# A change to a kernel

A Trainium2 kernel in Tile. Each change is traced through the code before it is run; then its result is given, and at the end why.

## The inputs

From the reference program:

~~~python
D_MODEL = 1024
BATCH = 1
SEQ = 512
DEPTH = 1
MEM_LEN = 256
HG_HEADS = 4
HG_KEY_DIM = 128
HG_VAL_DIM = 128
HG_CHUNK = 64
HG_QK = HG_HEADS * HG_KEY_DIM
HG_V = HG_HEADS * HG_VAL_DIM
SB_HEADS = 8
SB_HEAD_DIM = 64
SB_W = SB_HEADS * SB_HEAD_DIM
SB_BLOCK = 128
XA_HEADS = 4
XA_HEAD_DIM = D_MODEL // XA_HEADS
XA_W = XA_HEADS * XA_HEAD_DIM
N_GROUPS = 4
EXPERTS_PER_GROUP = 4
N_EXPERTS = N_GROUPS * EXPERTS_PER_GROUP
TOP_K_INNER = 2
EXPERT_FF = 512
IN_SPLITS = (HG_QK, HG_QK, HG_V, HG_V, SB_W, SB_W, SB_W, D_MODEL, D_MODEL)
N_IN = HG_QK * 2 + HG_V * 2 + SB_W * 3 + D_MODEL * 2
LN_EPS = 1e-5
RMS_EPS = 1e-6
DN_ALPHA = (2 * DEPTH) ** 0.25
DN_BETA = (8 * DEPTH) ** -0.25
kernel_name = "hybrid_hgrn2_stickbreaking_hmoe_deepnorm"
_drawn_inputs = setup_inputs
def setup_inputs(seed: int = 0) -> dict:
    key = jax.random.key(seed)
    ks = jax.random.split(key, 32)
    f32 = jnp.float32
    def nrm(k, shape, scale):
        return jax.random.normal(k, shape, f32) * scale
    def gain(k, shape):
        return jnp.ones(shape, f32) + 0.02 * jax.random.normal(k, shape, f32)
    return {
        "x": nrm(ks[0], (BATCH, SEQ, D_MODEL), 1.0),
        "mem": nrm(ks[1], (BATCH, MEM_LEN, D_MODEL), 1.0),
        "ln_in_g": gain(ks[2], (D_MODEL,)),
        "ln_in_b": nrm(ks[3], (D_MODEL,), 0.02),
        "w_in": nrm(ks[4], (DEPTH, D_MODEL, N_IN), D_MODEL ** -0.5),
        "hg_lb_logits": nrm(ks[5], (DEPTH + 1, HG_QK), 0.1),
        "hg_norm_g": gain(ks[6], (DEPTH, HG_VAL_DIM)),
        "w_branch_a": nrm(ks[7], (DEPTH, HG_V, D_MODEL), HG_V ** -0.5 * DN_BETA),
        "w_branch_b": nrm(ks[8], (DEPTH, SB_W, D_MODEL), SB_W ** -0.5 * DN_BETA),
        "w_mix_out": nrm(ks[9], (DEPTH, D_MODEL, D_MODEL), D_MODEL ** -0.5 * DN_BETA),
        "ln1_g": gain(ks[10], (DEPTH, D_MODEL)),
        "ln1_b": nrm(ks[11], (DEPTH, D_MODEL), 0.02),
        "xa_wq": nrm(ks[12], (DEPTH, D_MODEL, XA_W), D_MODEL ** -0.5),
        "xa_wk": nrm(ks[13], (DEPTH, D_MODEL, XA_W), D_MODEL ** -0.5),
        "xa_wv": nrm(ks[14], (DEPTH, D_MODEL, XA_W), D_MODEL ** -0.5 * DN_BETA),
        "xa_wo": nrm(ks[15], (DEPTH, XA_W, D_MODEL), XA_W ** -0.5 * DN_BETA),
        "ln2_g": gain(ks[16], (DEPTH, D_MODEL)),
        "ln2_b": nrm(ks[17], (DEPTH, D_MODEL), 0.02),
        "router_wg": nrm(ks[18], (DEPTH, D_MODEL, N_GROUPS), D_MODEL ** -0.5),
        "router_bg": nrm(ks[19], (DEPTH, N_GROUPS), 0.01),
        "router_we": nrm(ks[20], (DEPTH, D_MODEL, N_EXPERTS), D_MODEL ** -0.5),
        "router_be": nrm(ks[21], (DEPTH, N_EXPERTS), 0.01),
        "moe_w1": nrm(ks[22], (DEPTH, N_EXPERTS, D_MODEL, EXPERT_FF), D_MODEL ** -0.5),
        "moe_w3": nrm(ks[23], (DEPTH, N_EXPERTS, D_MODEL, EXPERT_FF), D_MODEL ** -0.5),
        "moe_w2": nrm(ks[24], (DEPTH, N_EXPERTS, EXPERT_FF, D_MODEL), EXPERT_FF ** -0.5 * DN_BETA),
        "ln3_g": gain(ks[25], (DEPTH, D_MODEL)),
        "ln3_b": nrm(ks[26], (DEPTH, D_MODEL), 0.02),
    }
def setup_inputs(seed=0):
    import zlib
    import numpy as np
    out = dict(_drawn_inputs(seed))
    spreads = {}
    factors = {'hg_lb_logits': 4.735,
     'hg_norm_g': 27.669,
     'router_bg': 22.019,
     'router_be': 34.094,
     'ln3_g': 21.811,
     'ln3_b': 21.869}
    for name, (base, spread) in spreads.items():
        noise = np.random.default_rng([zlib.crc32(name.encode()), seed]).standard_normal(out[name].shape)
        drawn = base * np.exp(spread * noise) if base else spread * noise
        out[name] = __import__('jax').numpy.asarray(drawn.astype(out[name].dtype))
    for name, factor in factors.items():
        out[name] = (out[name] * factor).astype(out[name].dtype)
    return out
~~~

## The kernel

This version passes the check below. Parts that the changes do not touch are left out, as marked.

~~~python
from contextlib import ExitStack
import concourse.bass as bass
import concourse.tile as tile
from concourse import mybir
from concourse._compat import with_exitstack
F32 = mybir.dt.float32
F32R = mybir.dt.float32r
BF = mybir.dt.bfloat16
I8 = mybir.dt.int8
I32 = mybir.dt.int32
AF = mybir.ActivationFunctionType
ALU = mybir.AluOpType
AX = mybir.AxisListType
P = 128
T = 512
NT = 4
D = 1024
ALPHA = 2.0 ** 0.25
WARM = 14
class Weights:
    def __init__(self, nc, ahead):
        self.nc, self.ahead = nc, ahead
        self.other = ()
# ... lines 24 to 34 stand in the diff
        self.load()
    def load(self):
        while self.raw_free and self.loaded < len(self.src):
            ap, buf = self.src[self.loaded], self.raw_free.pop(0)
            self.nc.sync.dma_start(buf.rearrange("p (k n) -> p k n", n=ap.shape[-1]), ap)
            self.raw[self.loaded] = buf
            self.loaded += 1
    def prepare(self, upto):
        while self.split <= min(upto, self.limit, len(self.src) - 1):
            j = self.split
            if not self.out_free:
                return
            hi, lo = self.own[j] = self.out_free.pop(0)
            raw = self.raw.pop(j)
            self.nc.scalar.copy(hi, raw)
            eng = self.nc.gpsimd if j in self.other else self.nc.vector
            eng.tensor_tensor(lo, raw, hi.bitcast(F32), op=ALU.subtract)
            n = self.src[j].shape[-1]
            self.parts[j] = tuple(a.rearrange("p (k n) -> p k n", n=n) for a in (hi, lo))
            self.split += 1
# ... lines 55 to 63 stand in the diff
            self.out_free.append(out)
    def keep(self, out):
        self.kept = out
        self.out_free = [o for o in self.out_free if o is not out]
@with_exitstack
def tile_kernel(ctx, tc, x, mem, ln_in_g, ln_in_b, w_in, hg_lb_logits, hg_norm_g, w_branch_a, w_branch_b,
                w_mix_out, ln1_g, ln1_b, xa_wq, xa_wk, xa_wv, xa_wo, ln2_g, ln2_b,
                router_wg, router_bg, router_we, router_be, moe_w1, moe_w3, moe_w2, ln3_g, ln3_b, out):
    nc = tc.nc
    ctx.enter_context(tc.manual_schedule())
    pp = ctx.enter_context(tc.tile_pool(name="pp", bufs=1))
    ps = ctx.enter_context(tc.tile_pool(name="ps", bufs=4, space=bass.MemoryType.PSUM))
# ... lines 76 to 78 left out
    W = Weights(nc, 2)
    def block(w, c0, nk):
        return [W.add(w[2 * q * P:(2 * q + 2) * P, c0:c0 + 512].rearrange("(k p) n -> p k n", p=P))
                for q in range(nk // 2)]
    q_i, q_f, q_q, q_g, q_qs, q_ks, q_vs = (block(w_in, c, 8) for c in (1024, 512, 0, 1536, 2048, 2560, 3072))
    q_ga = [block(w_in, c, 8) for c in (3584, 4096)]
    q_ba = [block(w_branch_a, c, 4) for c in (0, 512)]
    q_gb = [block(w_in, c, 8) for c in (4608, 5120)]
    q_bb = [block(w_branch_b, c, 4) for c in (0, 512)]
    q_mix, q_k = ([block(w, c, 8) for c in (0, 512)] for w in (w_mix_out, xa_wk))
    q_v = [block(xa_wv, 0, 8)]
# ... lines 90 to 106 stand in the diff
        return ps.tile([P, 512], F32, tag="ms", name=nc.get_next_instruction_name() + "_ms")
    def slot(i, shape, dt=F32, name=None):
        return pp.tile(shape, dt, tag=f"slot{i}", name=name)
    def work(name, shape, dt=F32, bufs=2):
        return pp.tile(shape, dt, tag=name, bufs=bufs, name=nc.get_next_instruction_name() + name)
    xres = pp.tile([P, NT, D], F32, tag="xres", name="xres")
    nc.sync.dma_start(xres[:, 0], x[0:P])
    def row_bcast(ap, n):
        return bass.AP(tensor=ap.tensor, offset=ap.offset, ap=[[0, P], [1, n]])
    gb_in = pp.tile([P, 2, D], F32, tag="gb", name="gb_in")
    for i, v in enumerate((ln_in_g, ln_in_b)):
        nc.sync.dma_start(gb_in[:, i], row_bcast(v, D))
    def load_gb(g, b):
        t = pp.tile([P, 2, D], F32, tag="gb", name=nc.get_next_instruction_name() + "gb")
        nc.gpsimd.dma_start(t[:, 0], row_bcast(g, D))
        nc.gpsimd.dma_start(t[:, 1], row_bcast(b, D))
        return t[:, 0], t[:, 1]
    raws = pp.tile([P, 4, 1024], F32, name="raws")
    def out_tile(i):
        t = pp.tile([P, 2, 1024], F32R, tag=f"out{i}", name=nc.get_next_instruction_name() + "_out")
        return t[:, 0], t[:, 1]
    outs = [out_tile(i) for i in range(4)]
    W.buffers([raws[:, i] for i in range(2)], outs)
    nc.sync.dma_start(xres[:, 1], x[P:2 * P])
    W.buffers([raws[:, i] for i in (2, 3)])
    for t in (2, 3):
        nc.sync.dma_start(xres[:, t], x[t * P:(t + 1) * P])
    ident = pp.tile([P, P], F32, name="ident")
    nc.gpsimd.memset(ident, 1.0)
    nc.gpsimd.affine_select(ident, ident, pattern=[[-1, P]], compare_op=ALU.is_equal, fill=0.0, base=0,
                            channel_multiplier=1)
    mhalf = pp.tile([P, 16], F32, name="mhalf")
    nc.gpsimd.memset(mhalf, -0.5)
    def mm3(o, lh, ll, rh, rl, start, stop):
        nc.tensor.matmul(o, lh, rh, start=start, stop=False)
        nc.tensor.matmul(o, lh, rl, start=False, stop=False)
        nc.tensor.matmul(o, ll, rh, start=False, stop=stop)
    def split(hi, lo, src):
        nc.scalar.copy(hi, src)
        nc.vector.tensor_tensor(lo, src, hi.bitcast(F32), op=ALU.subtract)
    side = []
    def tick(n=1.0):
        for s in list(side):
            s[1] -= n
            while s[1] <= 0:
                try:
                    s[1] += next(s[0]) or 1
                except StopIteration:
                    side.remove(s)
                    break
    def begin(gen, wait=0):
        side.append([gen, wait])
    def finish(gen=None):
        while side:
            tick()
# ... lines 162 to 165 left out
    def ln_stats(xt, st=None):
        if st is None:
            st = work("bnst", [P, 2, 6])
            half_stats(xt, st, 0)
        half_stats(xt, st, 1)
        mv = work("bnmv", [P, 4], bufs=4)
# ... lines 172 to 175 left out
    def normalise(xt, mv, gb):
        nc.vector.scalar_tensor_tensor(xt, xt, mv[:, 0:1], gb[0], op0=ALU.subtract, op1=ALU.mult)
# ... lines 178 to 180 left out
    def transposed(xt, hi, lo, t, nk=8, reverse=False):
        for q in range(nk // 4):
            p = msp()
            for i in range(4):
                nc.tensor.transpose(p[:, i * P:(i + 1) * P], xt[:, (4 * q + i) * P:(4 * q + i + 1) * P], ident)
# ... lines 186 to 188 left out
            split(hi[q][:, :, t * P:(t + 1) * P], lo[q][:, :, t * P:(t + 1) * P], pv)
    def piece(a, qi, qn, w, xh, xl, nk=2):
        for kk in range(nk):
            k = nk * qi + kk
            mm3(a, xh(k), xl(k), w[0][:, kk], w[1][:, kk], k == 0, k == nk * qn - 1)
    def natural(qs, xh, xl, evac, tiles=range(NT), before=None):
        accs = [acc() for t in tiles]
        for qi, j in enumerate(qs):
            if before:
                before(qi)
            w = W.get(j)
            for t, a in zip(tiles, accs):
                piece(a, qi, len(qs), w, lambda k: xh(k, t), lambda k: xl(k, t))
                if j == qs[-1]:
                    evac(t, a)
                tick()
            W.done(j)
    def natural_major(qss, xh, xl, evac, before=None):
        for t in range(NT):
            if before:
                before(t)
            for c, qs in enumerate(qss):
                a = acc()
                for qi, j in enumerate(qs):
                    piece(a, qi, len(qs), W.get(j), lambda k: xh(k, t), lambda k: xl(k, t))
                    if t == NT - 1:
                        W.done(j)
                    if j == qs[-1]:
                        evac(c, t, a)
                    tick()
    def trans(qs, xh, xl, evac, n=T):
        accs = [acc() for m in range(4)]
        for qi, j in enumerate(qs):
            wh, wl = W.get(j)
            for m, a in enumerate(accs):
                for kk in range(2):
                    k = 2 * qi + kk
                    mm3(a[:, :n], wh[:, kk, m * P:(m + 1) * P], wl[:, kk, m * P:(m + 1) * P], xh(k), xl(k), k == 0,
                        k == 2 * len(qs) - 1)
                if j == qs[-1]:
                    evac(m, a[:, :n])
                tick()
            W.done(j)
    def trans_major(qs, xh, xl, evac):
        ws = [W.get(j) for j in qs]
        for m in range(4):
            a = acc()
# ... lines 236 to 256 left out
    W.other = q_i
# ... lines 258 to 356 left out
    wx = pp.tile([P, 2, T], F32, name="wx")
# ... lines 358 to 481 left out
    QS = pp.tile([P, 2, 4, T], F32R, tag="xres", name="sbQ")
# ... lines 483 to 592 left out
    W.kept = None
    W.buffers([sbk.rearrange("p a n -> p (a n)")[:, 0:D]], [out_tile(3)])
    xres = pp.tile([P, NT, D], F32, tag="xres", name="xres1")
# ... lines 596 to 638 left out
    W.other = q_k[0][0:3:2]
# ... lines 640 to 653 left out
    def project_v(cb):
        natural(q_v[cb], lambda k, t: meTh[:, k, t * P:(t + 1) * P], lambda k, t: meTl[:, k, t * P:(t + 1) * P],
                lambda t, a: split(VX[cb][:, 0, t], VX[cb][:, 1, t], a), tiles=range(2))
# ... lines 657 to 661 left out
    def project_q(hp):
        for i in range(2):
            qT[2 * hp + i] = slot(((4, 7), (11, 12))[hp][i], [P, 2, 2, T], F32R, name=f"qX{hp}{i}")
        def ev_q(m, a):
            t = qT[2 * hp + m // 2]
            split(t[:, 0, m % 2], t[:, 1, m % 2], a)
# ... lines 668 to 670 left out
    def scores(h, tp):
        s = msp()
        for u in range(2):
            t = 2 * tp + u
            for kk in range(2):
                mm3(s[:, u * 256:(u + 1) * 256], qT[h][:, 0, kk, t * P:(t + 1) * P],
                    qT[h][:, 1, kk, t * P:(t + 1) * P], KX[h // 2][:, 0, h % 2 * 2 + kk],
                    KX[h // 2][:, 1, h % 2 * 2 + kk], kk == 0, kk == 1)
        mx = work("xamx", [P, 8], bufs=4)
        nc.vector.tensor_reduce(mx[:, 0:2], s.rearrange("p (u m) -> p u m", u=2), op=ALU.max, axis=AX.X)
        nc.vector.tensor_scalar(mx[:, 2:4], mx[:, 0:2], -1.0 / 16, None, op0=ALU.mult)
        x = ex[h, tp] = wx[:, tp]
        for u in range(2):
            us = slice(u * 256, (u + 1) * 256)
            nc.scalar.activation(x[:, us], s[:, us], AF.Exp, bias=mx[:, 2 + u:3 + u], scale=1.0 / 16,
                                 accum_out=mx[:, 4 + u:5 + u])
        nc.vector.reciprocal(mx[:, 6:8], mx[:, 4:6])
        for u in range(2):
            us = slice(u * 256, (u + 1) * 256)
            nc.vector.tensor_scalar(x[:, us], x[:, us], mx[:, 6 + u:7 + u], None, op0=ALU.mult)
    def turn(h, tp):
        if tp == 0:
            xt[h] = [msp(), msp()]
        x = ex.pop((h, tp))
        for u in range(2):
            t = 2 * tp + u
            for mc in range(2):
                nc.tensor.transpose(xt[h][mc][:, t * P:(t + 1) * P], x[:, u * 256 + mc * P:u * 256 + (mc + 1) * P],
                                    ident)
        if tp == 1:
            PT[h] = []
            for mc in range(2):
                hi = work("w2k", [P, T], F32R, bufs=5)
                lo = work("w2k", [P, T], F32R, bufs=5)
                split(hi, lo, xt[h][mc])
                PT[h].append((hi, lo))
    def attend(h, vc):
        o = msp()
        cs = slice(h % 2 * 256 + vc * P, h % 2 * 256 + (vc + 1) * P)
        for mc in range(2):
            mm3(o, VX[h // 2][:, 0, mc, cs], VX[h // 2][:, 1, mc, cs], *PT[h][mc], mc == 0, mc == 1)
        if not oX:
            oX.extend(slot(t, [P, 8, 2, P], F32R, name=f"oX{t}") for t in range(NT))
        for t in range(NT):
            nc.scalar.copy(oX[t][:, 2 * h + vc, 0], o[:, t * P:(t + 1) * P])
        for t in range(NT):
            nc.vector.tensor_tensor(oX[t][:, 2 * h + vc, 1], o[:, t * P:(t + 1) * P],
                                    oX[t][:, 2 * h + vc, 0].bitcast(F32), op=ALU.subtract)
    def ring(tags):
        for i in tags:
            r = slot(i, [P, 2, D], name=f"ring{i}")
            rings[i] = [r[:, 0], r[:, 1]]
            W.buffers(rings[i])
    rings, attended = {}, []
    def cross_start():
        for h, part in ((0, scores), (0, turn), (1, scores)):
            for tp in range(2):
                part(h, tp)
                yield 2
    def cross_rest():
        for h, part in ((0, attend), (1, turn), (2, scores), (1, attend), (2, turn), (3, scores), (2, attend),
                        (3, turn), (3, attend)):
            for i in range(2):
                part(h, i)
                yield 1.05
            if part is attend:
                attended.append(h)
            if (h, part) == (1, attend):
                ring([13])
            if (h, part) == (3, scores):
                ring((11, 12, 6))
    rw = pp.tile([P, 8, 20], F32, name="rw")
    nc.gpsimd.dma_start(rw[:, :, 0:4], router_wg[0].rearrange("(k p) n -> p k n", p=P))
    nc.gpsimd.dma_start(rw[:, :, 4:20], router_we[0].rearrange("(k p) n -> p k n", p=P))
    rbias = pp.tile([P, 20], F32, name="rbias")
    nc.gpsimd.dma_start(rbias[:, 0:4], row_bcast(router_bg, 4))
    nc.gpsimd.dma_start(rbias[:, 4:20], row_bcast(router_be, 16))
    gb_p = pp.tile([P, 2, 8], F32, name="gb_p")
    for i, v in enumerate((ln2_g, ln2_b)):
# ... lines 750 to 758 left out
    def oc(part):
        return lambda k, t: oX[t][:, k, part]
    st2 = pp.tile([P, NT, 2, 6], F32, name="st2")
    def ev_wo0(t, a):
        residual(0)(t, a)
        half_stats(xres[:, t], st2[:, t], 0)
    wgb = pp.tile([P, 8, 2, 20], F32, name="wgb")
    rcon = pp.tile([P, 2, 20], F32, name="rcon")
    wsum = []
    def route_consts():
        ones = wsum.pop()
        p = msp()
# ... lines 771 to 773 left out
        yield 1
    def before_wo(qi):
        while qi not in attended:
            tick()
        if qi == 2:
            for i in range(2):
                nc.vector.tensor_tensor(wgb[:, :, i], rw, gb_p[:, i, :, None].to_broadcast([P, 8, 20]), op=ALU.mult)
            wsum.append(work("w2k", [P, P + 40], bufs=5))
            nc.gpsimd.memset(wsum[0][:, 0:P], 1.0)
# ... lines 783 to 792 stand in the diff
    room = [s8[:, 0], rw.rearrange("p k n -> p (k n)")]
    used = [0, 0]
    def take(shape, dt=F32, where=0):
        n = 1
        for d in shape:
            n *= d
        w = n if dt != BF else n // 2
        t = room[where][:, used[where]:used[where] + w]
        used[where] += w
        t = t if dt == F32 else t.bitcast(dt)
        names = "abcde"[:len(shape)]
        if len(shape) == 1:
            return t
        return t.rearrange(f"p ({' '.join(names)}) -> p {' '.join(names)}", **{n: d for n, d in zip(names, shape)})
    slots_b = take([P], BF)
    nc.gpsimd.iota(slots_b, pattern=[[1, P]], base=1, channel_multiplier=0, allow_small_or_imprecise_dtypes=True)
    ones_b = take([P], BF)
    nc.gpsimd.memset(ones_b, 1.0)
    tri_b = take([P], BF)
# ... lines 812 to 814 left out
    place_v = take([2, NT])
# ... lines 816 to 819 left out
    x2d = tc.dram_tile([T, D], F32, name="x2d")
    NE = 16
    Mb = take([NT, NE], BF)
    m = take([2, NT, NE])
    pm = take([2, NT, NE])
    pos = take([2, NT])
    spare = room[0][:, used[0] + 64 * 2 :used[0] + 64 * 5]
    C = take([5, 2, NT, NE], BF)
    gates = take([3, 2, NT])
    logits = take([NT, 5, 4])
    rank = take([NT, 5, 4], where=1)
    gexp = take([NT, 6], where=1)
# ... lines 832 to 834 left out
    nc.gpsimd.tensor_tensor(fold, ident[:, 0:20], ident[:, 32:52], op=ALU.add)
    for g in (2, 3):
        nc.gpsimd.tensor_tensor(fold, fold, ident[:, 32 * g:32 * g + 20], op=ALU.add)
    def route_in(t, q):
        p = msp()
        for i in range(4):
            nc.tensor.transpose(p[:, i * P:(i + 1) * P], xres[:, t, (4 * q + i) * P:(4 * q + i + 1) * P], ident)
        x2T[t, q] = work("w2k", [P, 4, P], bufs=5)
        nc.scalar.copy(x2T[t, q].rearrange("p k n -> p (k n)"), p)
    def route_scores(t, q):
        if q == 0:
            rtp[t] = msp()
        for i in range(4):
            nc.tensor.matmul(rtp[t][32 * i:32 * i + 32, 0:P], wgb[:, 4 * q + i].rearrange("p a n -> p (a n)")[:, 0:32],
                             x2T[t, q][:, i], start=q == 0, stop=q == 1)
        if q == 1:
            nc.scalar.copy(turned_in, rtp[t][:, 0:P])
    def route_fold(t):
        nc.tensor.matmul(rtp[t][:, P:P + 20], turned_in, fold, start=True, stop=True)
    def route_x2(t, eng):
        normalise(xres[:, t], mvs[t], gb2)
        eng.dma_start(x2d[t * P:(t + 1) * P], xres[:, t])
    def route_base(t):
        for n in range(2):
            ns = slice(n * T, (n + 1) * T)
            z = work("w2k", [P, T], bufs=5)
            nc.scalar.mul(z, xres[:, t, ns], ALPHA)
            nc.gpsimd.dma_start(yd[t * P:(t + 1) * P, ns], z)
# ... lines 863 to 869 left out
    def route_choose(ts):
        L, R = logits[:, ts], rank[:, ts]
        n = L.shape[1]
        A = work("w2k", [P, n, 5, 4, 4], bufs=5)
# ... lines 874 to 884 left out
        for r in range(2):
            nc.vector.tensor_scalar(experts(m[:, r, ts]), R[:, :, 1:5], float(r + 1), None, op0=ALU.is_equal)
    def route_place(ts):
        p = msp()
# ... lines 889 to 897 left out
        for t in range(ts.start, ts.stop):
            oh0[t] = hgc[:, t % 3 * P:(t % 3 + 1) * P]
            nc.vector.tensor_scalar(oh0[t], slots_b, pos0[:, t:t + 1], None, op0=ALU.is_equal)
# ... lines 901 to 903 left out
                                    place_v[:, :, t, None, None].to_broadcast([P, 2, 2, NE]), op=ALU.mult)
        nc.vector.tensor_reduce(pos[:, :, ts], pm[:, :, ts], op=ALU.add, axis=AX.X)
    def one_hots():
        oh = work("w2k", [P, 2, NT, P], BF, bufs=5)
        oh_b.extend(oh[:, r] for r in range(2))
# ... lines 909 to 914 stand in the diff
    def gather0(t, q):
# ... lines 916 to 930 stand in the diff
        nc.vector.tensor_reduce(top, L[:, :, 0], op=ALU.max, axis=AX.X)
        yield 0.35
        nc.vector.tensor_tensor(tmp, L[:, :, 0], top.unsqueeze(2).to_broadcast([P, NT, 4]), op=ALU.subtract)
        yield 0.35
        d = rank[:, :, 1:5]
        nc.vector.tensor_tensor(d, experts(m[:, 1]), experts(m[:, 0]), op=ALU.subtract)
        yield 0.35
        nc.vector.tensor_tensor(d, d, L[:, :, 1:5], op=ALU.mult)
        yield 0.35
        nc.vector.tensor_reduce(gates[:, 0, 1], d, op=ALU.add, axis=AX.XY)
        yield 0.35
        nc.scalar.activation(tmp, tmp, AF.Exp)
        nc.scalar.activation(gates[:, 0, 1], gates[:, 0, 1], AF.Exp)
        nc.scalar.activation(silu_in, mhalf[:, 0:1], AF.Silu)
    def route_gates_rest():
        L, top, tmp = logits, gexp[:, :, 4], gexp[:, :, 0:4]
        nc.vector.tensor_reduce(gates[:, 0, 0], tmp, op=ALU.add, axis=AX.X)
        yield 0.35
        nc.vector.scalar_tensor_tensor(gates[:, 0, 0], gates[:, 0, 1], 1.0, gates[:, 0, 0], op0=ALU.add, op1=ALU.mult)
        yield 0.35
        nc.vector.reciprocal(gates[:, 0, 0], gates[:, 0, 0])
        yield 0.35
        nc.vector.tensor_tensor(gates[:, 0, 1], gates[:, 0, 0], gates[:, 0, 1], op=ALU.mult)
        yield 0.35
        f = lambda x: x.rearrange("p r t -> p (r t)")
        for i in range(3):
            part = gparts[:, i]
            nc.vector.tensor_copy(part, f(gates[:, i]))
            if i < 2:
                nc.vector.tensor_tensor(f(gates[:, i + 1]), f(gates[:, i]), part, op=ALU.subtract)
            nc.vector.tensor_tensor(C[:, 2 + i].rearrange("p r t e -> p (r t) e"), m.rearrange("p r t e -> p (r t) e"),
                                    part[:, :, None].to_broadcast([P, 2 * NT, NE]), op=ALU.mult)
            yield 0.35
    gparts = take([3, 2 * NT], BF)
    all_rt = [(r, t) for t in range(NT) for r in range(2)]
    def gather(e):
        nc.gpsimd.indirect_dma_start(out=gbr[:, 1], out_offset=None, in_=x2d[:, :],
                                     in_offset=bass.IndirectOffsetOnAxis(ap=gidx[:, e:e + 1], axis=0),
                                     bounds_check=T - 1, oob_is_err=False)
    mvs = {}
    def route_first(t):
        route_in(t, 0)
        yield 1
        route_scores(t, 0)
    def route_second(t):
        route_in(t, 1)
        yield 1
        route_scores(t, 1)
        route_x2(t, nc.gpsimd)
        yield 1
        route_fold(t)
        route_logits(t)
        if t > 0:
            ts = slice(t // 2 * 2, t + 1)
            route_choose(ts)
        yield 2
# ... lines 987 to 989 left out
        if t == 1:
            yield 1
            route_told(ts)
    def ev_wo(c, t, a):
        residual(1)(t, a)
# ... lines 995 to 1002 stand in the diff
    nc.gpsimd.iota(iota16, pattern=[[1, NE]], base=0, channel_multiplier=0, allow_small_or_imprecise_dtypes=True)
    blk = wgb.rearrange("p k a n -> p (k a n)")[:, 0:4 * NE * 3].rearrange("p (a e b) -> p a e b", a=4, e=NE)
    nth = take([8], where=1)
    nc.gpsimd.iota(nth, pattern=[[1, 8]], base=1, channel_multiplier=0, allow_small_or_imprecise_dtypes=True)
# ... lines 1007 to 1018 stand in the diff
    gather0(0, 1)
    route_fold(t)
    W.buffers([xres[:, 0]])
    gather0(2, 0)
    gather0(2, 1)
    normalise(xres[:, t], mvs[t], gb2)
    nc.scalar.dma_start(x2d[t * P:(t + 1) * P], xres[:, t])
    route_logits(t)
    route_choose(slice(t, t + 1))
# ... lines 1028 to 1038 stand in the diff
    nc.gpsimd.iota(bv, pattern=[[0, NE], [P, 3]], base=P, channel_multiplier=0, allow_small_or_imprecise_dtypes=True)
    f1, c1 = fl.rearrange("p a b -> p (a b)"), cum.rearrange("p a b -> p (a b)")
    def count_tokens():
# ... lines 1042 to 1047 stand in the diff
        nc.vector.tensor_reduce(cum[:, 0, 0:1], f1, op=ALU.add, axis=AX.X)
        nc.vector.tensor_copy(more[:, 8:9], cum[:, 0, 0:1])
    def list_blocks():
        nc.vector.tensor_tensor_scan(c1, f1, f1, 0.0, ALU.add, ALU.bypass)
        w, hit = (scratch[0][:, i * 512:i * 512 + 384].rearrange("p (a b) -> p a b", a=8) for i in range(2))
        nc.vector.tensor_tensor(hit, c1[:, None, :].to_broadcast([P, 8, 48]),
                                nth[:, :, None].to_broadcast([P, 8, 48]), op=ALU.is_equal)
        nc.vector.tensor_tensor(hit, hit, f1[:, None, :].to_broadcast([P, 8, 48]), op=ALU.mult)
        for i, v in enumerate((ev, bv)):
# ... lines 1057 to 1059 left out
    def more_blocks():
        n = nc.values_load(more[0:1, 8:9], min_val=0, max_val=7)
        with tc.If(n > 0):
# ... lines 1063 to 1065 left out
    def scatter(y, idx):
        nc.gpsimd.indirect_dma_start(out=yd[:, :], out_offset=bass.IndirectOffsetOnAxis(ap=idx, axis=0),
                                     in_=y, in_offset=None, bounds_check=T - 1,
                                     oob_is_err=False, compute_op=ALU.add)
    def one_block():
        nc.vector.tensor_copy(more[:, 0:1], listed[:, 0, 0:1])
        e = nc.sync.value_load(more[0:1, 0:1], min_val=0, max_val=NE - 1)
        eq = pp.tile([P, NE], F32, name="ob_eq", tag="rtL", bufs=2)
        nc.vector.tensor_scalar(eq, iota16, listed[:, 0, 0:1], None, op0=ALU.is_equal)
        xo, xoT, *g2 = scratch
        t3 = xo[:, 0:3 * NT * 2 * NE].rearrange("p (k t r e) -> p k t r e", k=3, t=NT, r=2)
        po = work("ob64", [P, 64], bufs=1)
# ... lines 1078 to 1080 left out
        nc.vector.tensor_scalar(po[:, 0:4], po[:, 0:4], listed[:, 1, 0:1], None, op0=ALU.subtract)
        cb = work("oh2", [P, NT, 5], BF, bufs=1)
# ... lines 1083 to 1090 left out
        for t in range(NT):
            nc.vector.tensor_scalar(oh[:, t], slots_b, po[:, t:t + 1], None, op0=ALU.is_equal)
        p = msp()
        for t in range(NT):
            nc.tensor.matmul(p[:, 0:5], oh[:, t], cb[:, t], start=t == 0, stop=t == NT - 1)
        ix = work("obx", [P, 1], I32, bufs=1)
        nc.vector.tensor_reduce(po[:, 8:9], p[:, 0:2], op=ALU.add, axis=AX.X)
        nc.vector.tensor_scalar(ix[:, 0:1], po[:, 8:9], 4096.0, None, op0=ALU.add)
        nc.vector.tensor_reduce(po[:, 4:5], p[:, 2:5], op=ALU.add, axis=AX.X)
        nc.gpsimd.memset(xo, 0.0)
        nc.gpsimd.indirect_dma_start(out=xo, out_offset=None, in_=x2d[:, :],
                                     in_offset=bass.IndirectOffsetOnAxis(ap=ix[:, 0:1], axis=0),
                                     bounds_check=T - 1, oob_is_err=False)
        for q in range(2):
            p = acc()
            for i in range(4):
                nc.tensor.transpose(p[:, i * P:(i + 1) * P], xo[:, (4 * q + i) * P:(4 * q + i + 1) * P], ident)
            nc.scalar.copy(xoT[:, q * 512:(q + 1) * 512], p)
        n = 0
        def fetch(src):
            nonlocal n
            w = g2[n % 2]
            n += 1
            nc.sync.dma_start(w.rearrange("p (k n) -> p k n", n=src.shape[-1]), src)
            return w
        def dyn(w, r0, r1):
            return w[0, bass.ds(e, 1), r0:r1].rearrange("e (k p) n -> p (e k) n", p=P)
        hs = []
        for w in (moe_w1, moe_w3):
            a = acc()
            for q in range(4):
                b = fetch(dyn(w, 2 * q * P, (2 * q + 2) * P))
                for kk in range(2):
                    k = 2 * q + kk
                    nc.tensor.matmul(a, xoT[:, k * P:(k + 1) * P], b[:, kk * 512:(kk + 1) * 512], start=k == 0,
                                     stop=k == 7)
            hs.append(a)
        h, ht = xo[:, 0:T], xo[:, T:]
        nc.scalar.activation(h, hs[0], AF.Silu)
        nc.vector.tensor_tensor(h, h, hs[1], op=ALU.mult)
        p = msp()
        for i in range(4):
            nc.tensor.transpose(p[:, i * P:(i + 1) * P], h[:, i * P:(i + 1) * P], ident)
        nc.scalar.copy(ht, p)
        a = [acc(), acc()]
        for k in range(4):
            b = fetch(dyn(moe_w2, k * P, (k + 1) * P))
            for j in range(2):
                nc.tensor.matmul(a[j], ht[:, k * P:(k + 1) * P], b[:, j * 512:(j + 1) * 512], start=k == 0, stop=k == 3)
        for j in range(2):
            nc.scalar.activation(xoT[:, j * 512:(j + 1) * 512], a[j], AF.Copy, scale=po[:, 4:5])
        scatter(xoT, ix[:, 0:1])
        nx = work("ob64", [P, 64], bufs=1)
        nc.vector.tensor_copy(nx[:, 0:14].rearrange("p (a b) -> p a b", a=2), listed[:, :, 1:8])
        nc.vector.tensor_copy(listed[:, :, 0:7], nx[:, 0:14].rearrange("p (a b) -> p a b", a=2))
    told = msp()
    route_base(t)
    route_told(slice(2, 4))
    one_hots()
    def tell():
        count_tokens()
        sums(told[:, 0:NE], [(r, t, k) for r, t in all_rt for k in range(2)])
        nc.vector.tensor_scalar(gidx, told[:, 0:NE], 4096.0, None, op0=ALU.add)
        gather(1)
        yield 1
        W.buffers([xres[:, 2], xres[:, 3]])
        count_blocks()
        nc.vector.tensor_copy(tok, told[:, 0:NE])
        yield 0.5
        yield from route_gates()
    def tell_gates():
        yield 0.5
        yield from route_gates_rest()
# ... lines 1164 to 1231 stand in the diff
        if e == 13:
            scratch.extend(W.raw_free.pop() for i in range(4))
            more_blocks()
            W.buffers(scratch)
# ... lines 1236 to 1248 stand in the diff
        free.extend(b for b in W.raw_free if not any(b is h for h in rings[r]))
        iota_t = free.pop()[:, 0:T]
        nc.gpsimd.iota(iota_t, pattern=[[1, T]], base=-4096, channel_multiplier=0,
# ... lines 1252 to 1258 stand in the diff
        return r
    def load_tiles(ts):
# ... lines 1261 to 1273 stand in the diff
            nc.tensor.matmul(o[n], own[e][:, t * P:(t + 1) * P], yl[e][:, n], start=False, stop=stop)
# ... lines 1275 to 1297 stand in the diff
    halves = [slice(n * T, (n + 1) * T) for n in range(2)]
    def from_memory(t):
        for n in range(2):
            nc.tensor.matmul(os[t][n], ident, zs[t][:, halves[n]], start=False, stop=False)
    def sums_vector(t):
        bn = work("bnst", [P, 2, 6])
# ... lines 1304 to 1308 left out
    def totals(t):
        for n in range(2):
            zn = zs[t][:, halves[n]]
            if t == 2:
                nc.scalar.activation(zn, os[t][n], AF.Copy, accum_out=st[:, t, n:n + 1])
# ... lines 1314 to 1316 left out
    def mean(t):
        s = st[:, t]
        nc.vector.tensor_scalar(s[:, 2:3], s[:, 0:1], s[:, 1:2], -1.0 / D, op0=ALU.add, op1=ALU.mult)
    def deviation(t):
        s = st[:, t]
        nc.scalar.activation(sq, zs[t], AF.Square, bias=s[:, 2:3], accum_out=s[:, 3:4])
        nc.gpsimd.tensor_scalar(s[:, 4:5], s[:, 3:4], 1.0 / D, 1e-5, op0=ALU.mult, op1=ALU.add)
        rsqrt(s[:, 5:6], s[:, 4:5])
    def centred(t):
        op = ALU.subtract if t == 0 else ALU.add
        if t:
            nc.vector.scalar_tensor_tensor(ys[t], zs[t], st[:, t, 2:3], gs[0], op0=op, op1=ALU.mult)
        else:
            for n in range(2):
                nc.vector.scalar_tensor_tensor(ys[t][:, halves[n]], os[t][n], st[:, t, 2:3], gs[0][:, halves[n]],
                                               op0=op, op1=ALU.mult)
    def scaled(t, h):
        nc.scalar.mul(ys[t][:, h], ys[t][:, h], st[:, t, 5:6])
        nc.gpsimd.tensor_tensor(ys[t][:, h], ys[t][:, h], gs[1][:, h], op=ALU.add)
        nc.sync.dma_start(out[t * P:(t + 1) * P, h], ys[t][:, h])
    def shifted(t, parts):
        for h in parts:
            nc.vector.scalar_tensor_tensor(ys[t][:, h], ys[t][:, h], st[:, t, 5:6], gs[1][:, h], op0=ALU.mult,
                                           op1=ALU.add)
            nc.sync.dma_start(out[t * P:(t + 1) * P, h], ys[t][:, h])
# ... lines 1342 to 1349 left out
    scaled(0, slice(0, D))
# ... lines 1351 to 1365 left out
    shifted(2, [slice(0, D)])
    centred(3)
    shifted(3, halves)
_INS = ['x', 'mem', 'ln_in_g', 'ln_in_b', 'w_in', 'hg_lb_logits', 'hg_norm_g', 'w_branch_a', 'w_branch_b',
        'w_mix_out', 'ln1_g', 'ln1_b', 'xa_wq', 'xa_wk', 'xa_wv', 'xa_wo', 'ln2_g', 'ln2_b', 'router_wg',
        'router_bg', 'router_we', 'router_be', 'moe_w1', 'moe_w3', 'moe_w2', 'ln3_g', 'ln3_b']
_OUTS = [((1, 512, 1024), 'float32')]
def kernel(**inputs):
# ... lines 1374 to 1380 left out
    for name in _INS:
        a = _np.ascontiguousarray(inputs[name])
        arrays[f"in_{name}_dram"] = a
        args.append(nc.dram_tensor(f"in_{name}_dram", a.shape, _mybir.dt.from_np(a.dtype), kind="ExternalInput").ap())
    for i, (shape, dtype) in enumerate(_OUTS):
        dt = _mybir.dt.from_np(_np.dtype(dtype))
        args.append(nc.dram_tensor(f"out_{i}_dram", shape, dt, kind="ExternalOutput").ap())
# ... lines 1388 to 1390 left out
    got = tuple(r.results[0][f"out_{i}_dram"] for i in range(len(_OUTS)))
    return got[0]
~~~

## The check

Each version is built for the chip and then run in the instruction-level simulator with its race detector on. The run must end, and the outputs must be finite and agree with the reference within bounds. A version can fail by a data race, a semaphore race, a deadlock, NaN or inf, wrong values, a read of memory that it has not written, or a refusal by the build. The simulator fills memory that was never written with NaN and refuses most reads of bytes that still belong to an earlier tile. Tile gives a tile its slot at its first write; tiles of one tag take their slots in the order in which the code first writes them, while other ready work may be reordered; a deadlock over slots is found when the kernel is built. The race detector takes semaphore waits and drains, with what follows from them, as order. Queue order serves between TensorE's matmuls and transposes, except in the row-tile case below; on another engine it does not order a compute instruction's write after an earlier compute instruction's read, whatever the distance. It also counts as data races, when nothing orders them, two engines on one PSUM bank and 32-partition quadrant, reads included; two matmuls from different row tiles of one tiling mode into one bank and quadrant; and two Pool instructions in which different Q7 cores both read or both write the same 16 partitions, the cores being counted from each operand's start partition. A wait on an engine's compute instruction covers its earlier compute instructions. Most reads of SBUF or PSUM bytes last written under another tensor's name are refused, padding included.

## Change 1, to the kernel above

~~~diff
--- before.py
+++ after.py
@@ -24,11 +24,16 @@
         self.src, self.raw_free, self.raw, self.parts = [], [], {}, {}
         self.out_free, self.own = [], {}
         self.kept = None
+        self.plain = set()
         self.loaded = self.split = 0
         self.limit = 1 << 30
-    def add(self, ap):
+    def add(self, ap, plain=False):
         self.src.append(ap)
-        return len(self.src) - 1
+        j = len(self.src) - 1
+        if plain:
+            self.plain.add(j)
+            self.limit = min(self.limit, j - 1)
+        return j
     def buffers(self, raw=(), out=()):
         self.raw_free += raw
         self.out_free += out
@@ -55,9 +60,15 @@
             self.raw_free.append(raw)
             self.load()
     def get(self, j):
+        if j in self.plain:
+            return self.raw[j]
         self.prepare(j + self.ahead)
         return self.parts[j]
     def done(self, j):
+        if j in self.plain:
+            self.raw_free.append(self.raw.pop(j))
+            self.load()
+            return
         del self.parts[j]
         out = self.own.pop(j)
         if out is not self.kept:
@@ -90,17 +101,14 @@
     q_xq = [block(xa_wq, c, 8) for c in (0, 512)]
     q_v.append(block(xa_wv, 512, 8))
     q_wo = [block(xa_wo, c, 8) for c in (0, 512)]
-    q_w1, q_w3, q_w2 = {}, {}, {}
+    q_up, q_w2 = {}, {}
     for e in range(17):
         if e < 16:
-            q_w1[e] = block(moe_w1[0, e], 0, 8)
-        if e < 15:
-            q_w3[e] = block(moe_w3[0, e], 0, 8)
+            q_up[e] = [tuple(W.add(w[0, e].rearrange("(p q k) n -> q p (k n)", q=4, k=2)[q][:, None], True)
+                             for w in (moe_w1, moe_w3)) for q in range(4)]
         if e > 0:
-            q_w2[e - 1] = [W.add(moe_w2[0, e - 1, k * P:(k + 1) * P].rearrange("(k p) n -> p k n", p=P))
+            q_w2[e - 1] = [W.add(moe_w2[0, e - 1, k * P:(k + 1) * P].rearrange("(k p) n -> p k n", p=P), True)
                            for k in range(4)]
-        if e == 15:
-            q_w3[e] = block(moe_w3[0, e], 0, 8)
     def acc():
         return ps.tile([P, 512], F32, tag="acc", name=nc.get_next_instruction_name() + "_acc")
     def msp():
@@ -783,10 +791,7 @@
             nc.vector.tensor_reduce(wsum[0][:, P:], wgb.rearrange("p k a n -> p (a n) k"), op=ALU.add, axis=AX.X)
         if qi == 3:
             finish()
-            W.buffers([wx.rearrange("p a n -> p (a n)")])
             begin(route_consts())
-    W.limit = q_wo[1][-1]
-    W.other = q_w1[0] + q_w3[0][1::2]
     natural(q_wo[0], oc(0), oc(1), ev_wo0, before=before_wo)
     s8 = slot(8, [P, 2, D], name="s8")
     W.buffers([s8[:, 1]])
@@ -909,6 +914,8 @@
         for t in range(NT):
             for r in range(2):
                 nc.vector.tensor_scalar(oh_b[r][:, t], slots_b, pos[:, r, t:t + 1], None, op0=ALU.is_equal)
+    def by_chunk(x):
+        return x.rearrange("t (p c) -> t c p", c=8)
     oh0 = {}
     pos0 = take([NT])
     xg0 = []
@@ -916,15 +923,16 @@
         if t == 1:
             xg0.append(acc())
         for k in range(4):
-            c = (4 * q + k) * P
-            nc.tensor.matmul(xg0[q][:, k * P:(k + 1) * P], xres[:, t, c:c + P], oh0[t],
+            nc.tensor.matmul(xg0[q][:, k * P:(k + 1) * P], by_chunk(xres[:, t])[:, 4 * q + k], oh0[t],
                              start=t == 1 and k == 0, stop=t == NT - 1 and k == 3)
     def sums(o, items):
         for i, (r, t, k) in enumerate(items):
             nc.tensor.matmul(o, oh_b[r][:, t], C[:, k, r, t], start=i == 0, stop=i == len(items) - 1)
     gidx = take([NE], I32)
-    gate = take([NE], F32)
+    gate = take([NE])
+    gates_at = wgb.rearrange("p k a n -> p (k a n)")[:, 192:240].rearrange("p (a e) -> p a e", a=3)
     tok = take([NE])
+    tally = take([NE], I32)
     silu_in = take([1])
     def route_gates():
         L, top, tmp = logits, gexp[:, :, 4], gexp[:, :, 0:4]
@@ -995,8 +1003,6 @@
         mvs[t] = ln_stats(xres[:, t], st2[:, t])
         if t < NT - 1:
             ring([t])
-        if t == 2:
-            W.limit = q_w1[0][1]
         if t < NT - 1:
             begin(route_second(t), 2)
     iota16 = take([NE], where=1)
@@ -1007,12 +1013,13 @@
     listed = take([2, 8], where=1)
     more = take([10], I32, where=1)
     natural_major([q_wo[1]], oc(0), oc(1), ev_wo, before=lambda t: begin(route_first(t), 2))
+    for i in range(4):
+        r = pp.tile([P, 2, D], F32, tag=f"out{i}", name=f"ringout{i}")
+        W.buffers([r[:, 0], r[:, 1]])
     gather0(1, 0)
     finish()
     t = NT - 1
     route_in(t, 1)
-    W.limit, W.ahead = len(W.src), 4
-    W.prepare(q_w1[0][3])
     gather0(1, 1)
     route_scores(t, 1)
     gather0(0, 0)
@@ -1028,11 +1035,10 @@
     route_place(slice(t, t + 1))
     gather0(3, 0)
     gather0(3, 1)
-    W.limit, W.ahead = len(W.src), 4
-    W.prepare(q_w1[0][1])
-    xgT = slot(3, [P, 2, 8, P], F32R, name="xgT")
+    xgT = slot(3, [P, 2, 8, P], name="xgT")
     for q in range(2):
-        split(xgT[:, 0, 4 * q:4 * q + 4], xgT[:, 1, 4 * q:4 * q + 4], xg0[q].rearrange("p (k n) -> p k n", n=P))
+        (nc.scalar.copy, nc.vector.tensor_copy)[q](xgT[:, 0, 4 * q:4 * q + 4],
+                                                   xg0[q].rearrange("p (k n) -> p k n", n=P))
     W.buffers([xres[:, 1]])
     ev, bv, fl, cum = (blk[:, i] for i in range(4))
     nc.gpsimd.iota(ev, pattern=[[1, NE], [0, 3]], base=0, channel_multiplier=0, allow_small_or_imprecise_dtypes=True)
@@ -1042,6 +1048,7 @@
         p = counts[0] = msp()
         for t in range(NT):
             nc.tensor.matmul(p[:, 0:NE], ones_b, Mb[:, t], start=t == 0, stop=t == NT - 1)
+        nc.vector.tensor_copy(tally, p[:, 0:NE])
     counts = [None]
     def count_blocks():
         nc.vector.tensor_tensor(fl, counts[0][:, 0:NE, None].to_broadcast([P, NE, 3]), bv, op=ALU.is_gt)
@@ -1164,68 +1171,96 @@
         yield 2
         sums(told[:, NE:2 * NE], [(r, t, k) for r, t in all_rt for k in range(2, 5)])
         nc.vector.tensor_copy(gate, told[:, NE:2 * NE])
+        yield 1
+        for i, (s0, n) in enumerate(((0, 64), (64, 32), (96, 32))):
+            for k in range(0, P, n):
+                nc.tensor.matmul(told[k:k + n, (i + 2) * NE:(i + 3) * NE], ident[:, s0:s0 + n], gate, start=True, stop=True)
+        nc.vector.tensor_copy(gates_at, told[:, 2 * NE:5 * NE].rearrange("p (a e) -> p a e", e=NE))
     gbr = pp.tile([P, 2, D], F32, tag="gb", name="ringgb")
+    ys = [gbr[:, 0], wx.rearrange("p a n -> p (a n)")]
     scratch = []
     def turn_in(e):
-        t, xg = xgT, gbr[:, 1]
+        xg = by_chunk(gbr[:, 1])
         for q in range(2):
             p = msp()
             for i in range(4):
-                nc.tensor.transpose(p[:, i * P:(i + 1) * P], xg[:, (4 * q + i) * P:(4 * q + i + 1) * P], ident)
-            split(t[:, 0, 4 * q:4 * q + 4], t[:, 1, 4 * q:4 * q + 4], p.rearrange("p (k n) -> p k n", n=P))
+                nc.tensor.transpose(p[:, i * P:(i + 1) * P], xg[:, 4 * q + i], ident)
+            (nc.scalar.copy, nc.vector.tensor_copy)[q](xgT[:, e % 2, 4 * q:4 * q + 4],
+                                                       p.rearrange("p (k n) -> p k n", n=P))
     begin(tell(), 2)
-    hT = {}
-    def up(e, qs):
-        a = acc()
-        for qi, j in enumerate(qs):
-            piece(a, qi, 4, W.get(j), lambda k: xgT[:, 0, k], lambda k: xgT[:, 1, k])
-            W.done(j)
+    hT, beyond = {}, {}
+    def further(e, part):
+        n = beyond[e]
+        with tc.If(n > 64):
+            part(0)
+            with tc.If(n > 96):
+                part(1)
+    def up(e):
+        x, a, b = xgT[:, e % 2], acc(), acc()
+        ws = []
+        for q, js in enumerate(q_up[e]):
+            ws.append([W.get(j) for j in js])
+            for k in range(2):
+                c = 2 * q + k
+                for i, w in enumerate(reversed(ws[q])):
+                    nc.tensor.matmul(a[64 * i:64 * i + 64], x[:, c, 0:64], w[:, k * 512:(k + 1) * 512], start=c == 0,
+                                     stop=c == 7)
             tick()
-        return a
-    def hidden(e, between=None):
-        a = up(e, q_w1[e])
-        sl = work("w2k", [P, T], bufs=5)
-        if e > 0:
-            nc.scalar.activation(sl, a, AF.Silu)
-        if between:
-            between()
-        b = up(e, q_w3[e])
         if e == 0:
             finish()
-            nc.scalar.activation(sl, a, AF.Silu)
-        nc.vector.tensor_tensor(sl, sl, b, op=ALU.mult)
-        return sl
+        beyond[e] = nc.tensor.value_load(tally[0:1, e:e + 1], min_val=0, max_val=T)
+        def part(g):
+            for c in range(8):
+                for i in range(4):
+                    o = c % 2 * 512 + i % 2 * 256
+                    nc.tensor.matmul(b[32 * i:32 * i + 32, 256 * g:256 * g + 256],
+                                     x[:, c, 64 + 32 * g:96 + 32 * g], ws[c // 2][i // 2][:, o:o + 256],
+                                     start=c == 0, stop=c == 7)
+        further(e, part)
+        for js in q_up[e]:
+            for j in js:
+                W.done(j)
+        h = work("w2k", [P, T], bufs=5)
+        for s, gated, other in ((slice(0, 64), a[64:128], a[0:64]), (slice(64, 128), b[0:64], b[64:128])):
+            nc.scalar.activation(h[s], gated, AF.Silu)
+            nc.vector.tensor_tensor(h[s], h[s], other, op=ALU.mult)
+        return h
     def turn_hidden(e, h, p=None):
         p = p or msp()
         for i in range(4):
             nc.tensor.transpose(p[:, i * P:(i + 1) * P], h[:, i * P:(i + 1) * P], ident)
-        hT[e] = (work("w2k", [P, T], F32R, bufs=5), work("w2k", [P, T], F32R, bufs=5))
-        split(*hT[e], p)
-    def down(e, last=False):
-        a = [acc(), acc()]
-        hh, hl = hT.pop(e)
-        for k, j in enumerate(q_w2[e]):
-            wh, wl = W.get(j)
+        x = work("w2k", [P, T], bufs=5)
+        nc.vector.tensor_copy(x, p)
+        hT[e] = x.rearrange("p (k n) -> p k n", n=P)
+    def down(e):
+        x, a, b = hT.pop(e), acc(), acc()
+        ws = [W.get(j) for j in q_w2[e]]
+        for k, w in enumerate(ws):
             for n in range(2):
-                ns = slice(n * 512, (n + 1) * 512)
-                mm3(a[n], hh[:, k * P:(k + 1) * P], hl[:, k * P:(k + 1) * P], wh[:, 0, ns], wl[:, 0, ns], k == 0,
-                    k == 3)
+                nc.tensor.matmul(a[64 * n:64 * n + 64], x[:, k, 0:64], w[:, n * 512:(n + 1) * 512], start=k == 0,
+                                 stop=k == 3)
+            tick()
+        def part(g):
+            for k, w in enumerate(ws):
+                s = slice(64 + 32 * (k // 2), 96 + 32 * (k // 2))
+                for i in range(4):
+                    nc.tensor.matmul(b[32 * i:32 * i + 32, 256 * g:256 * g + 256], x[:, 2 * g + k % 2, s],
+                                     w[:, 256 * i:256 * i + 256], start=k == 0, stop=k == 3)
+        further(e, part)
+        for j in q_w2[e]:
             W.done(j)
-            tick()
-        if last:
-            return a
         finish()
-        ys = gbr[:, 0]
+        y = ys[e % 2]
         for n in range(2):
-            nc.scalar.activation(ys[:, n * 512:(n + 1) * 512], a[n], AF.Copy, scale=gate[:, e:e + 1])
-        if e < NE - 3:
-            scatter(ys, gidx[:, e:e + 1])
+            s = slice(64 * n, 64 * n + 64)
+            nc.scalar.activation(y[0:64, n * 512:(n + 1) * 512], a[s], AF.Copy, scale=gates_at[s, 0, e:e + 1])
+        for i in range(4):
+            s, c = slice(32 * i, 32 * i + 32), slice(256 * i, 256 * i + 256)
+            nc.scalar.activation(y[64:96, c], b[s, 0:256], AF.Copy, scale=gates_at[s, 1, e:e + 1])
+            nc.vector.tensor_scalar(y[96:128, c], b[s, 256:512], gates_at[s, 2, e:e + 1], None, op0=ALU.mult)
+        return y
     for e in range(NE - 1):
-        if e == 13:
-            W.ahead = 2
-        h = hidden(e)
-        if e == 13:
-            W.ahead = 4
+        h = up(e)
         turn_in(e + 1)
         if e + 2 < NE:
             gather(e + 2)
@@ -1236,13 +1271,12 @@
         if e == 0:
             begin(tell_gates())
         if e > 0:
-            down(e - 1)
+            scatter(down(e - 1), gidx[:, e - 1:e])
         turn_hidden(e, h)
-    W.ahead = 2
     own, os, yh, yl, zs, gs, free = {}, {}, {}, {}, {}, {}, []
     def owners(iota_t, e):
         own[e] = work("w2k", [P, T], F32R, bufs=5)
-        nc.gpsimd.tensor_scalar(own[e], iota_t, tok[:, e:e + 1], None, op0=ALU.is_equal)
+        nc.vector.tensor_scalar(own[e], iota_t, tok[:, e:e + 1], None, op0=ALU.is_equal)
     def last_loads():
         assert W.loaded == len(W.src)
         r = next(i for i in rings if all(any(b is f for f in W.raw_free) for b in rings[i]))
@@ -1252,7 +1286,6 @@
                        allow_small_or_imprecise_dtypes=True)
         for e in (NE - 2, NE - 1):
             owners(iota_t, e)
-        scatter(gbr[:, 0], gidx[:, NE - 3:NE - 2])
         for i, v in enumerate((ln3_g, ln3_b)):
             gs[i] = free.pop()
             nc.gpsimd.dma_start(gs[i], row_bcast(v, D))
@@ -1261,13 +1294,11 @@
         for t in ts:
             zs[t] = free.pop()
             nc.gpsimd.dma_start(zs[t], yd[t * P:(t + 1) * P])
-    def gated(e, a, room):
+    def parts(e, y, room):
         b = slot(room, [P, 2, 2, T], F32R, name=f"yg{e}")
         yh[e], yl[e] = b[:, 0], b[:, 1]
         for n in range(2):
-            nc.scalar.activation(yh[e][:, n], a[n], AF.Copy, scale=gate[:, e:e + 1])
-            nc.vector.scalar_tensor_tensor(yl[e][:, n], a[n], gate[:, e:e + 1], yh[e][:, n].bitcast(F32),
-                                           op0=ALU.mult, op1=ALU.subtract)
+            split(yh[e][:, n], yl[e][:, n], y[:, n * T:(n + 1) * T])
     def combine(e, t, o, start, stop):
         for n in range(2):
             nc.tensor.matmul(o[n], own[e][:, t * P:(t + 1) * P], yh[e][:, n], start=start, stop=False)
@@ -1275,23 +1306,14 @@
     def begin_tile(t):
         os[t] = [acc(), acc()] if t % 2 else [msp(), msp()]
         combine(NE - 2, t, os[t], True, False)
-    def between():
-        r = last_loads()
-        a = down(NE - 2, True)
-        W.limit = q_w3[NE - 1][3]
-        W.prepare(W.limit)
-        gated(NE - 2, a, r)
-        W.limit += 1
-        W.other = W.other + [W.limit]
-    h = hidden(NE - 1, between)
+    h = up(NE - 1)
+    r = last_loads()
     load_tiles(range(NT))
-    p = msp()
+    parts(NE - 2, down(NE - 2), r)
+    turn_hidden(NE - 1, h)
     begin_tile(0)
-    turn_hidden(NE - 1, h, p)
-    W.limit = len(W.src)
     begin_tile(1)
-    a = down(NE - 1, True)
-    gated(NE - 1, a, 3)
+    parts(NE - 1, down(NE - 1), 3)
     st = pp.tile([P, NT, 8], F32, name="st3")
     sq = free.pop(0)
     ys = [free.pop(0) for t in range(NT)]
~~~

### Trace

1. Hunks in order.
- `Weights`: `plain` pieces are served from the raw buffer and freed in `done`; `limit` stops at the first plain index minus 1.
- `q_up[e]`: 4 pairs of w1/w3 pieces [128, 1, 1024], row `8p + 2q + k`; `q_w2` plain.
- `wx` leaves the raw ring; `limit` and `other` settings go.
- `by_chunk`: column `8p + c`, used in `gather0`.
- New `gates_at` (`wgb` columns 192:240) and `tally` (int32).
- Four fp32 tiles on tags `out0`..`out3` add 8 raw buffers.
- `xgT` holds two experts in fp32; copies replace `split`.
- `count_tokens` writes `tally`.
- `tell_gates`: 10 matmuls into `told[:, 32:80]`, copied to `gates_at`.
- `ys = [gbr[:, 0], wx]`; `up` and `down` use `acc` banks `a`, `b`, with `b` written under `tc.If`.
- `scatter` moves into the loop; `owners` moves to VectorE; the tail is reordered.

2. Do rows and columns match? Piece q holds row `8p + 2q + k` at columns `512k`. `up` pairs it with `x[:, c]`, `c = 2q + k`, and `by_chunk` gives feature `8p + c`. For q=3, k=1, p=5 both sides give 47. `reversed(ws[q])` puts w3 into `a[0:64]` and w1 into `a[64:128]`, the half passed as `gated`. The pairing holds.

3. Layout of `b`. In `up`, quadrant i, half g: i=0,1 hold w1 columns 0:256 and 256:512 for slots `64 + 32g` onward, and i=2,3 hold w3. So `h[64:96, 256g:]` carries hidden units 0:256 and `h[96:128, 256g:]` units 256:512. After the transpose, `down` takes `x[:, 2g + k % 2, s]`, units from `256(k // 2) + 128(k % 2) = 128k`, the rows of w2 piece k. For g=1, k=3: chunk 3, columns 96:128, units 384:512. This is right whenever both parts run.

4. Accumulation flags. The Trainium skill's page "PSUM — Partial Sum Buffer" states that a first matmul clears written-bits, not data, over the bank and the quadrants it writes. `a[0:64]` and `a[64:128]` use separate quadrants. `part(1)` starts after `part(0)` has stopped, so no open group loses its bits. The `told` matmuls are single and follow both finished `sums`.

5. Enough raw buffers? Source order is up0, up1, w2_0, up2, w2_1, which is the order of use, and at most 12 pieces are needed for a step.
- At `e == 13`, `W.raw_free.pop()` runs 4 times. Outstanding are w2_12, up14, w2_13, up15, w2_14, w2_15, 32 pieces, so 36 buffers are needed.
- The printed `W.buffers` calls give 4 + 1 + 8 + 1 + 6 + 8 + 4 = 32, which looks short.
- The earlier version had 30 unsplit pieces there (32 less 2 with `ahead = 2`) and made the same 4 pops, so it held at least 34 buffers against 25 printed. Calls that are left out supply the rest.
- The change removes `wx` and adds 8: at least 41, above 36.
- The tail pops 12 buffers from at least 41 − 8 − 2 = 31.

6. Slots.
- `ringout{i}` is first written by a load issued after `natural_major`, the last reader of `out{i}`, since `limit` ends splitting at `q_wo[1][-1]`.
- `acc`, 4 slots: `up` takes 2 and `down` takes 2; at the tail `os[1]` and `down(15)` make 4.
- `w2k`, 5 slots, at the tail: `hT[14]`, `h`, two `own`, then `hT[15]`, at most 5.
No cycle forms.

7. Writers of the new names.
- `tally`: written in `count_tokens` at the start of `tell`; `finish()` at `e == 0` precedes `value_load`.
- `gates_at`: written in `tell_gates`; `down(0)` calls `finish()` before its `scale=gates_at[...]`. `blk` ends at column 192, where `gates_at` begins, and 240 ≤ 320.
- `xgT[:, 0]` comes from `xg0`; `xgT[:, 1]` comes from `turn_in(1)`, before `up(1)`.
- `y` is covered in full: rows 0:64 by 2 writes, rows 64:128 by 8.
Each of these has its writer ahead of its reader.

8. Engines and operands. No GpSimd instruction or DMA touches PSUM. `tensor_tensor(h[s], h[s], other)` has one PSUM input and one SBUF input. Plain fp32 matmuls write fp32 to PSUM at start partitions 0, 32, 64, 96, all with K = 128, so no row tiles differ. ScalarE on `b[s, 0:256]` and VectorE on `b[s, 256:512]` share bank and quadrant inside one tile, a pair that Tile serializes. `beyond[e]` is loaded on TensorE alone and both `If` bodies hold only matmuls. The Trainium skill does not say whether the builder accepts that, so it stays a possible refusal.

9. Scatters. The loop scatters experts 0 to 13, the last at `e = 14`, which replaces the call removed from `last_loads`. Experts 14 and 15 go through `parts`. `load_tiles` reads `yd` after the last scatter, under the same tensor name.

10. Who writes `b` before it is read? In `up`, the only writer is `part`, reached through `with tc.If(n > 64): part(0)` and the nested `with tc.If(n > 96): part(1)`. The readers stand outside both: `nc.scalar.activation(h[s], gated, AF.Silu)` on `b[0:64]` and `tensor_tensor` on `b[64:128]`, all 512 columns.
- n ≤ 64: nothing in the bank is written under this tile's name.
- 64 < n ≤ 96: columns 256:512 are unwritten. The start flag of `part(0)` leaves their old bytes in place.
- n > 96: fully written.
There is no `Else` branch and no memset of `b`. The `acc` slots have been filled by earlier tiles such as those of `natural`, so the Silu reads bytes of an earlier tile, and the simulator refuses that read.

11. Is the case reached? 512 tokens choose 2 experts each: 1024 picks over 16 experts, a mean of 64. Avoiding the read would need all 16 counts above 96, at least 1552 picks. Some expert therefore falls short on any input, and expert 0 does so unless it draws more than 96. `down` repeats the pattern with `b[s, 0:256]` and `b[s, 256:512]`, but `up(e)` comes first. NaN would need the read to be allowed, and the refusal precedes it.

12. Weighing. Steps 2 to 7 and 9 close. A refusal of the TensorE-only condition is possible and would come at build time, but no printed line shows it. The read of step 10 is certain on every schedule once the kernel runs. The forecast is a refused read of the `b` bank by the Silu in `up`, most likely for expert 0.

Verdict before the run: it reads memory that it has not written, or goes out of bounds (chance of passing: 7 in 100).

### Result

The version read memory that it had not written, or went out of bounds.

~~~text
RuntimeError: Attempt to read data for psum tensor I-5385_acc_5386 (id: 252) accessed memory that's potentially conflicting with
  - I-5141_acc_5142 (line 113, id: 240)
~~~

## Trying a fix

Step 10 found this fault: `I-5385_acc_5386` is, by its reasoning, the conditional bank `b`, still holding `I-5141_acc_5142` bytes; line 113 is the tile call in `acc()`. A repair must write all 512 columns outside the conditions, in `up` and likewise in `down`.

~~~diff
--- before.py
+++ after.py
@@ -1217,4 +1217,5 @@
                                      x[:, c, 64 + 32 * g:96 + 32 * g], ws[c // 2][i // 2][:, o:o + 256],
                                      start=c == 0, stop=c == 7)
+        nc.vector.memset(b, 0.0)
         further(e, part)
         for js in q_up[e]:
@@ -1247,4 +1248,5 @@
                     nc.tensor.matmul(b[32 * i:32 * i + 32, 256 * g:256 * g + 256], x[:, 2 * g + k % 2, s],
                                      w[:, 256 * i:256 * i + 256], start=k == 0, stop=k == 3)
+        nc.vector.memset(b, 0.0)
         further(e, part)
         for j in q_w2[e]:
~~~

Each `b` gets a full VectorE write before its branch, so skipped parts read as 0, while a taken part overwrites its half through its start flag and leaves the other half's data alone. Zeros stay finite through Silu and both gates. The first-write order of `acc` stays `a`, then `b`, with four slots. The remaining risk is a fault after expert 0 that the early refusal hid, such as a race around the conditions; a pass is more likely. Chance of passing: 72 in 100.

The patched version passed the check.

The pass confirms that the two memsets together close the refused read and that the simulator met no further fault; neither memset was tested alone, and the patched version was not run on a chip. The patch cures the fault: skipped parts of `b` now hold zeros for that expert. The matmuls of `part` must now wait for VectorE's write, even where both parts run. The try's sentence that a repair must write all 512 columns outside the conditions was too strict: writing the missing columns in an `Else` of each `If`, or keeping their reads under the same conditions, would also meet the rule. Neither of these was run.

## Why change 1 failed

The rule comes from the message: most reads of bytes that still belong to the slot's earlier tile are refused, as this one was, so every byte that such a read takes outside a branch must have been written under the new tile on whichever path was taken. Before the change the `acc` tiles of `up` and `down` were written unconditionally.

On a chip (not run) harm needs non-finite leftovers. The Trainium skill's page "PSUM — Partial Sum Buffer" says a first matmul clears bits, not data, so old bytes would be read as they stand.

The trace in hindsight. The forecast of the trace was right, and step 11 rightly showed that some expert reaches the read on any input. Step 5's count of 30 unsplit pieces holds: the earlier version ran `hidden(13)` with `W.ahead = 2`, so of the 32 pieces only w2_12[0:2] were split before the pops; its bound of 41 rests on left-out `W.buffers` calls. The first run reached the simulator, which settles the build doubts of steps 5, 6 and 8, including the TensorE-only condition. "Most likely for expert 0" is not confirmed by the message, which names neither expert nor function. The patched version passed with the TensorE-only conditions left in place.

To carry over. When a change moves the writers of a freshly allocated tile under `tc.If`, check every reader outside the branch for the skipped case. For most reads, each byte read needs a write under that tile's name on every path that reaches the read: for instance before the branch, or in both the `If` and its `Else`. Otherwise the read must stand under the same condition as the write.
